# A change to a kernel

A Trainium2 kernel in raw Bass. Each change is traced through the code before it is run; then its result is given, and at the end why.

## The inputs

From the reference program:

~~~python
D_MODEL = 1024
BATCH = 1
SEQ = 512
DEPTH = 1
HEAD_DIM = 64
ATTN_GROUPS = ((128, 1), (512, 4), (2048, 16))
N_GROUPS = len(ATTN_GROUPS)
ATTN_HEADS_PER_GROUP = 4
ATTN_GROUP_WIDTH = ATTN_HEADS_PER_GROUP * HEAD_DIM
Q_BLOCK = 128
ROPE_THETA = 10000.0
RWKV_HEADS = 8
RWKV_WIDTH = RWKV_HEADS * HEAD_DIM
DECAY_LORA = 32
ICLR_LORA = 32
GATE_LORA = 96
RWKV_GN_EPS = 64e-5
D_FF = 4 * D_MODEL
PLE_DIM = 256
NORM_EPS = 1e-6
ATTN_QKV_COLS = 3 * N_GROUPS * ATTN_GROUP_WIDTH
RWKV_SPLITS = (RWKV_WIDTH, 2 * RWKV_WIDTH, 3 * RWKV_WIDTH,
               3 * RWKV_WIDTH + DECAY_LORA, 3 * RWKV_WIDTH + DECAY_LORA + ICLR_LORA)
RWKV_COLS = 3 * RWKV_WIDTH + DECAY_LORA + ICLR_LORA + GATE_LORA
GATE_COLS = 2 * D_MODEL
IN_COLS = ATTN_QKV_COLS + RWKV_COLS + GATE_COLS
N_HEADS = 8
HEAD_DIM_2 = D_MODEL // (2 * N_HEADS)
V_DIM = 2 * HEAD_DIM_2
ATT_QK_WIDTH = N_HEADS * 2 * HEAD_DIM_2
ATT_V_WIDTH = N_HEADS * V_DIM
ROPE_DIM = HEAD_DIM_2 // 4
ROPE_THETA_2 = 500000.0
def setup_inputs(seed=0):
    out = dict(first_inputs(seed))
    for name, value in second_inputs(seed + 1).items():
        if name != "x":
            out[name + "_2"] = value
    return out
def setup_inputs(seed=0):
    import zlib
    import numpy as np
    out = dict(_drawn_inputs(seed))
    spreads = {}
    factors = {'rwkv_k_k': 6.808,
     'rwkv_k_a': 3.651,
     'rwkv_ln_w': 4.302,
     'rwkv_ln_b': 4.075,
     'mix_post_norm': 4.126,
     'ffn_pre_norm': 4.496,
     'ffn_post_norm': 4.948,
     'ple_post_norm': 5.343,
     'norm_attn_g_2': 7.651,
     'lam_q1_2': 8.0,
     'lam_k1_2': 8.0,
     'lam_q2_2': 7.937,
     'lam_k2_2': 5.943,
     'subln_g_2': 8.0,
     'norm_mlp_g_2': 4.869,
     'final_norm_g_2': 2.877}
    for name, (base, spread) in spreads.items():
        noise = np.random.default_rng([zlib.crc32(name.encode()), seed]).standard_normal(out[name].shape)
        drawn = base * np.exp(spread * noise) if base else spread * noise
        out[name] = __import__('jax').numpy.asarray(drawn.astype(out[name].dtype))
    for name, factor in factors.items():
        out[name] = (out[name] * factor).astype(out[name].dtype)
    return out
~~~

## The kernel

This version passes the check below. Parts that the changes do not touch are left out, as marked.

~~~python
from contextlib import ExitStack, contextmanager
import numpy as np
import concourse.bass as bass
from concourse import mybir
F32 = mybir.dt.float32
F32R = mybir.dt.float32r
I32 = mybir.dt.int32
ALU = mybir.AluOpType
ACT = mybir.ActivationFunctionType
P = 128
T = 512
D = 1024
KT = D // P
NT = T // P
# ... lines 15 to 20 left out
N_RWKV = 14
U_QKV = 0
U_LORA = U_QKV + N_QKV
U_RKV = U_LORA + 2
U_GATE = U_LORA + N_RWKV
U_UP = U_GATE + 2 * KT
# ... lines 27 to 30 left out
U_STEP = U_HEADS + 3
U_GATE2 = U_STEP + 32
N_EARLY = 6
U_OUT2 = U_GATE2 + 2 * KT - N_EARLY
# ... lines 35 to 40 stand in the diff
O_OUT = O_GATE + 2 * KT
O_FFN = O_OUT + KT
O_PLE = O_FFN + 48
O_HEADS = O_PLE + KT
# ... lines 45 to 50 stand in the diff
    if n == 7:
        kind = ("gate", 2 + qt)
    elif qt < 3:
        kind = ("head", 3 * (n + 1) + qt)
    elif n < 4:
        kind = ("pool", n)
# ... lines 57 to 64 stand in the diff
    return min((FILL_AHEAD + sum(FILL.values()) * hp + before) // KT, 2 * KT)
POST_NORMS = (1, 3, 4, 7)
INPUTS = (0, 2, None, 5, 6)
# ... lines 68 to 77 left out
MATS = ("ident", "ones", "head_ones", "head_mean")
SCAN_MASKS = ("pair_lower", "pair_upper", "before", "upto", "lvl1", "lvl2", "lvl3", "lvl4", "lvl5")
LAM_INIT = 0.8 - 0.6 * float(np.exp(-0.0))
def shape_constants():
# ... lines 82 to 92 left out
    row, col = i[:, None], i[None, :]
# ... lines 94 to 102 left out
    scan_masks = np.concatenate([m[n] for n in SCAN_MASKS], 1)
# ... lines 104 to 118 left out
    small = np.zeros((P, 68))
# ... lines 120 to 133 left out
    def do(self, instruction, name="chain"):
# ... lines 135 to 148 left out
        before = dict(self.count)
# ... lines 150 to 156 left out
def build(nc, a):
    ctx = ExitStack()
    with ctx:
        sems = {}
        def S(name):
            if name not in sems:
                sems[name] = ctx.enter_context(nc.semaphore(name))
            return sems[name]
        def sbuf(stack, name, shape, dt=F32):
            return stack.enter_context(nc.sbuf_tensor(name, shape, dt))
        h = sbuf(ctx, "h", [P, KT, T])
        raw = [sbuf(ctx, f"raw{i}", [P, KT, P]) for i in range(RING)]
        WH = [sbuf(ctx, f"w_high{i}", [P, KT, P], F32R) for i in range(RING)]
        WL = [sbuf(ctx, f"w_low{i}", [P, KT, P], F32R) for i in range(RING)]
        UH = sbuf(ctx, "u_high", [P, KT, T], F32R)
        UL = sbuf(ctx, "u_low", [P, KT, T], F32R)
        par = sbuf(ctx, "params", [P, N_PARAMS])
        mats = sbuf(ctx, "mats", [P, len(MATS) * P])
        small = sbuf(ctx, "small", [P, 68])
        rstd = sbuf(ctx, "rstd", [P, T])
        acc = sbuf(ctx, "acc", [P, T])
        roots = sbuf(ctx, "roots", [P, 2 * NT])
        sq = sbuf(ctx, "sq", [P, T])
        tmp = [sbuf(ctx, f"tmp{i}", [P, T]) for i in range(2)]
        PS = ctx.enter_context(nc.psum_tensor("PS", [P, 8, 512], F32))
        M = {n: mats[:, i * P:(i + 1) * P] for i, n in enumerate(MATS)}
        def col(name, j=0):
            return par[:, PARAM_COLS[name] + j:PARAM_COLS[name] + j + 1]
        def over(m, n=NT):
            return m.unsqueeze(1).to_broadcast([P, n, P])
        def blk(x):
            return x.rearrange("p (a b) -> p a b", b=P)
# ... lines 189 to 207 left out
        smask = sbuf(rw, "scan_masks", [P, len(SCAN_MASKS) * P])
        K_ = {n: smask[:, i * P:(i + 1) * P] for i, n in enumerate(SCAN_MASKS)}
        lora_w = sbuf(rw, "lora_w", [P, 512])
        lora_g = sbuf(rw, "lora_g", [P, 512])
# ... lines 212 to 251 left out
        aT = sbuf(b2, "attn_out2", [P, KT, T])
# ... lines 253 to 260 left out
        lamw = sbuf(b2w, "lam_work", [P, 8])
# ... lines 262 to 266 left out
        st2 = sbuf(b2w, "stats2", [P, 2, 8])
        pz, pa, pb = (sbuf(b2w, n, [P, 16 + T]) for n in ("pool_in", "pool_sum_a", "pool_sum_b"))
        b2p = ExitStack()
        DH = sbuf(b2p, "pool_high", [P, 4, T], F32R)
# ... lines 271 to 281 left out
        z_dram = nc.dram_tensor("z_spill", (N_RWKV, P, T), F32, kind="Internal").ap()
        gate_dram = nc.dram_tensor("gate_spill", (2 * KT, P, T), F32, kind="Internal").ap()
        def half_columns(x, l, half):
            return x.rearrange("p (q h b) -> p q h b", h=2, b=2 ** l)[:, :, half, :]
# ... lines 286 to 288 left out
            return S(f"out_evicted{o % 2}"), o // 2 + 1
        block = ctx.enter_context(nc.Block())
# ... lines 291 to 297 stand in the diff
                    sp.wait_ge(S("split_done"), g * RING + (s + 1 - RING))
                    sp.dma_start(raw[s][:], groups[g, s]).then_inc(S(f"raw_in{s}"), 16)
            for u in range((N_UNITS // RING) * RING, N_UNITS):
                sp.wait_ge(S("split_done"), u + 1 - RING)
                sp.dma_start(raw[u % RING][:], a["w"][u]).then_inc(S(f"raw_in{u % RING}"), 16)
            sp.wait_ge(S("stored"), 16 * KT)
        @block.gpsimd
        def _(pool):
            lane = Lane(pool, S, "pool")
            def split(s, arrived, free):
# ... lines 308 to 311 left out
                lane.do(nc.gpsimd.tensor_scalar(flat(WH[s][:]), flat(raw[s][:]), 1.0, 0.0, ALU.mult, ALU.add),
# ... lines 313 to 341 left out
        def _(pe):
            def mm(out, lhsT, rhs, start=True, stop=True):
                return nc.tensor.matmul(out, lhsT, rhs, start=start, stop=stop)
            def product(out, s, slices, high, low, wait_slice=None, start=True, stop=True, after_slice=None):
# ... lines 346 to 356 left out
            def unit(u, o, high, low, wait_slice=None, after_slice=None):
                pe.wait_ge(S("split_done"), u + 1)
                if u == U_STEP + POOLW_STEP + 1:
                    pe.wait_ge(S("pool_copied"), KT)
                if o >= 2:
                    pe.wait_ge(*evicted(o - 2))
                product(PS[:, o % 2, :], u % RING, ALL, high, low, wait_slice, after_slice=after_slice)\
                    .then_inc(S("units_done"), 1)
            class Filler:
                def __init__(self, u, o, n):
                    self.u, self.o, self.left, self.k = u, o, n * KT, 0
                def slices(self, n):
                    for _ in range(min(n, self.left)):
                        if self.k == 0:
                            pe.wait_ge(S("split_done"), self.u + 1)
                            pe.wait_ge(*evicted(self.o - 2))
                        x = product(PS[:, self.o % 2, :], self.u % RING, [(self.k, self.k)], UH, UL,
                                    start=self.k == 0, stop=self.k == KT - 1)
                        self.k, self.left = self.k + 1, self.left - 1
                        if self.k == KT:
                            x.then_inc(S("units_done"), 1)
                            self.k, self.u, self.o = 0, self.u + 1, self.o + 1
# ... lines 379 to 389 left out
            def keep_clock(n):
                for _ in range(n):
                    mm(PS[:, 2, 0:P], M["ones"], M["ones"])
            def spread(n):
                pe.wait_ge(S("diag_ready"), n + 1)
                mm(PS[:, 3, :], M["ones"], acc[:]).then_inc(S("rms_spread"), 1)
            def post_norm(n):
                keep_clock(10)
                pe.wait_ge(S("squares_summed"), KT * (POST_NORMS.index(n) + 1))
                sum_tokens(acc[:], True, True).then_inc(S("norm_summed"), 1)
# ... lines 400 to 403 left out
            def first_units(u, o, n, squares):
# ... lines 405 to 409 left out
                unit(u, o, UH, UL, lambda k: pe.wait_ge(S("u_low"), KT * INPUTS.index(n) + k + 1), add_squares)
                add_squares(KT - 1)
                unit(u + 1, o + 1, UH, UL, None, lambda k: spread(n) if k == 3 else None)
            def input_split(n):
                return lambda k: pe.wait_ge(S("u_low"), KT * n + k + 1)
            def after_qkv(o):
                pe.wait_ge(*evicted(o))
                if o < 12:
                    if o >= 2:
                        pe.wait_ge(S("roped"), o - 1)
                    mm(PS[:, 2 + o % 2, :], rot1[:], tmp[o % 2][:]).then_inc(S("rotated"), 1)
                else:
                    i = o - 12
                    if i >= 2:
                        pe.wait_ge(S("v_token"), i - 1)
                    for t in range(NT):
# ... lines 426 to 432 stand in the diff
                elif o > 1:
                    unit(U_QKV + o, O_QKV + o, UH, UL)
# ... lines 435 to 437 left out
            def scores(i):
                r, n = i // 4, i % 4
                half, row = n // 2, 64 * (n % 2)
# ... lines 441 to 446 left out
                for g in range(3):
                    q = aq[row:row + 64, 2 * g + half, r::4]
# ... lines 449 to 452 left out
            def turn_probs(i):
# ... lines 454 to 456 left out
                for j in range(6):
                    x = nc.tensor.transpose(PS[:, 4 + j // 4, (j % 4) * P:(j % 4 + 1) * P],
                                            sp1[i % 2][:, j * P:(j + 1) * P], M["ident"])
                x.then_inc(S("probs_turned"), 1)
            def values(i):
# ... lines 462 to 467 left out
                for j in range(6):
                    g, t = (0, j) if j < 4 else (j - 3, r)
# ... lines 470 to 485 stand in the diff
                pe.wait_ge(S("k_squared"), hp + 1)
                mm(PS[:, 2, :], M["head_ones"], sq[:]).then_inc(S("k_summed"), 1)
            def bonus_and_gate(hp):
# ... lines 489 to 505 stand in the diff
                    if n == 2:
                        pe.wait_ge(S("lora_used"), 3 * hp + 2)
# ... lines 508 to 511 left out
                    for t in range(NT):
                        x = nc.tensor.transpose(PS[:, bank, t * P:(t + 1) * P], src[:, t * P:(t + 1) * P], M["ident"])
                    x.then_inc(S("turned"), 1)
                def tokens(banks, lhsT, rhs, signal):
                    for t in range(NT):
                        b = slice(t * P, (t + 1) * P)
                        for e in range(2):
                            r = slice(64 * e, 64 * e + 64)
                            x = mm(PS[:, banks[e], b], lhsT[r, b], rhs[r, b])
                            if signal and t == NT - 1:
# ... lines 522 to 612 left out
                mm(PS[:, 5, :], M["head_mean"], FK[:]).then_inc(S("mean_done"), 1)
                gates.slices(FILL["mean"])
                pe.wait_ge(S("y_squared"), hp + 1)
                mm(PS[:, 4, :], M["head_mean"], sq[:]).then_inc(S("var_done"), 1)
# ... lines 617 to 631 left out
            for m in range(KT):
                unit(U_OUT + m, O_OUT + m, MH, ML,
                     (lambda k: pe.wait_ge(S("merged_low"), k + 1)) if m == 0 else None)
            post_norm(1)
            def feed_forward(U, O, norm, squares, high, low, hid):
                for half in range(2):
                    u, o = U + 32 * half, O + 24 * half
                    if half == 0:
                        first_units(u, o, norm, squares)
                        for j in range(2, 4):
                            unit(u + j, o + j, UH, UL)
# ... lines 643 to 654 stand in the diff
                                        start=w == 0, stop=w == 1).then_inc(S("units_done"), 1)
            feed_forward(U_FFN, O_FFN, 2, t8, FH, FL, 0)
            post_norm(3)
            for m in range(KT):
                unit(U_PLE + m, O_PLE + m, UH, UL, input_split(2) if m == 0 else None)
            post_norm(4)
            def after_heads(c, o):
# ... lines 662 to 664 left out
                src = tmp[o % 2]
                if c % 3 < 2:
                    x = mm(PS[:, 2, :], rot2[:], src[:])
                else:
                    for t in range(NT):
                        x = nc.tensor.transpose(PS[:, 2, t * P:(t + 1) * P], src[:, t * P:(t + 1) * P], M["ident"])
# ... lines 671 to 682 left out
            def turn_weights(i):
# ... lines 684 to 687 left out
                for j in range(qt + 1):
                    x = nc.tensor.transpose(PS[:, 3, j * P:(j + 1) * P], e2[i % 2][:, 0, j * P:(j + 1) * P], M["ident"])
                x.then_inc(S("weights_turned"), 1)
            def values2(i):
# ... lines 692 to 695 left out
                for j in range(qt + 1):
                    x = mm(PS[:, 6, qt * P:(qt + 1) * P], v2[n % 2][:, j, :], pt2[i % 2][:, j * P:(j + 1) * P],
                           j == 0, j == qt)
# ... lines 699 to 705 stand in the diff
                for m in range(KT):
                    pe.wait_ge(S("pooled_low"), m // 2 + 1)
                    if m == 0:
                        pe.wait_ge(*evicted(step_unit(POOLW_STEP - 1)[1]))
                        pe.wait_ge(*evicted(step_unit(POOLW_STEP - 2)[1]))
                    if m >= 2:
                        pe.wait_ge(S("pool_copied"), m - 1)
                    product(PS[:, m % 2, :], u % RING, [(m, m // 2)], DH, DL)\
                        .then_inc(S("pool_done") if m < KT - 1 else S("units_done"), 1)
            for o in range(3):
                if o == 0:
                    first_units(U_HEADS, O_HEADS, 5, t8)
                elif o > 1:
                    unit(U_HEADS + o, O_HEADS + o, UH, UL)
                after_heads(o, O_HEADS + o)
            for i in range(32 + 2):
# ... lines 722 to 724 left out
                if 1 <= i < 33:
                    (kind, c), o = step_unit(i - 1)
                    if kind == "head":
                        after_heads(c, o)
                if i < 32:
                    (kind, c), o = step_unit(i)
                    if kind == "pool_weights":
                        pool_products()
                    else:
                        unit(U_STEP + i, o, UH, UL)
                if 1 <= i < 33:
# ... lines 736 to 745 stand in the diff
            feed_forward(U_FFN2, O_FFN2, 6, aT, F2H, F2L, 32)
            post_norm(7)
        @block.scalar
        def _(act):
# ... lines 750 to 760 stand in the diff
            def split_high(n, m, gain, norm, squares=None):
                if gain:
                    f(UH[:, m, :], h[:, m, :], ACT.Identity, "u_high", scale=col(gain, m))
                else:
                    f(UH[:, m, :], h[:, m, :], ACT.Copy, "u_high")
                if norm is not None:
                    f(squares[:, m, :], h[:, m, :], ACT.Square, "squared")
            def square(src, norm, m):
                added = KT * POST_NORMS.index(norm) + m
                if added:
# ... lines 771 to 786 stand in the diff
                if i < 16:
                    p = 4 * (i % 2)
                    act.wait_ge(S("neg_max"), i + 1)
                    f(sp1[i % 2][:], sp1[i % 2][:], ACT.Exp, "exp1", scale=0.125, bias=st[:, p + 1:p + 2],
                      accum_out=st[:, p + 2:p + 3])
                if 1 <= i < 17:
# ... lines 793 to 795 left out
                    f(pt1[(i - 1) % 2][:], flat(PS[:, 4:6, :])[:, 0:768], ACT.Copy, "probs_copied")
                if i >= 2:
# ... lines 798 to 800 left out
                    f(oA[row, n // 2, r::4], PS[row, 6 + i % 2, 0:P], ACT.Copy, "o_copied")
                if i < N_RWKV:
                    act.wait_ge(*evicted(O_RWKV + i))
                    act.dma_start(z_dram[i], zs[i % 2][:]).then_inc(S(f"z_stored{i % 2}"), 16)
# ... lines 805 to 825 stand in the diff
                for j in range(stored[0], n):
                    act.wait_ge(*evicted(O_GATE + j))
                    act.dma_start(gate_dram[j], gs[j % 2][:]).then_inc(S(f"gate_stored{j % 2}"), 16)
                stored[0] = n
            def key_root(hp):
                act.wait_ge(S("kk_raw"), hp + 1)
                f(sq[:], kk, ACT.Square, "k_squared")
                act.wait_ge(S("k_summed"), hp + 1)
                f(sq[:], PS[:, 2, :], ACT.Sqrt, "k_root")
            def decays(hp):
                act.wait_ge(S("lora_done"), 3 * hp + 1)
                f(wsum, PS[:, 4, :], ACT.Sigmoid, "lora_used", bias=col("w0", hp))
                act.wait_ge(S("lora_done"), 3 * hp + 2)
                f(aa, PS[:, 5, :], ACT.Sigmoid, "lora_used", bias=col("a0", hp))
# ... lines 840 to 897 left out
            for m in range(2):
                f(PH[:, m, :], pf[:, m, :], ACT.Copy, "p_high")
# ... lines 900 to 907 left out
            def squash_gates(m):
                for j in range(2):
                    b = 2 * (m % 2) + j
                    act.wait_ge(S(f"gate_in{b}"), 16 * (m // 2 + 1))
                    f(gin[b][:], gin[b][:], ACT.Sigmoid, "gate_ready")
# ... lines 913 to 927 stand in the diff
                f(t8[:, m, :], PS[:, (O_OUT + m) % 2, :], ACT.Copy, lane.leaves(O_OUT + m))
            root(1)
            def feed_forward(U, O, high, hid, dst, norm):
                highs = high[:].rearrange("p (g j) t -> p g j t", j=4)
                outs = dst[:].rearrange("p (g j) t -> p g j t", j=2)
                for half in range(2):
                    o = O + 24 * half
                    with lane.loop(4, {"chain": 4, "hidden_high": 4}) as g:
                        for j in range(4):
                            act.wait_ge(S(f"out_evicted{(o + j) % 2}"), g * 2 + ((o + j) // 2 + 1))
                            f(tmp[j % 2][:], tmp[j % 2][:], ACT.Square)
                            f(highs[:, g, j, :], tmp[j % 2][:], ACT.Copy, "hidden_high")
                o += 16
                with lane.loop(4, {"squared": 2}) as g:
                    for j in range(2):
                        act.wait_ge(S(f"out_evicted{(o + j) % 2}"), g + ((o + j) // 2 + 1))
                        act.wait_ge(S("squares_summed"), g * 2 + (KT * POST_NORMS.index(norm) + j))
# ... lines 945 to 953 left out
            act.dma_start(pos[:], a["positions"].to_broadcast([P, T])).then_inc(S("block2_in"), 16)
            act.dma_start(rot2[:], a["rot2"]).then_inc(S("block2_in"), 16)
            act.dma_start(causal[:], a["causal"]).then_inc(S("block2_in"), 16)
            for j in range(4):
                act.dma_start(lam4[:, j, :], a[f"lam{j}"].to_broadcast([P, HD])).then_inc(S("block2_in"), 16)
# ... lines 959 to 963 left out
            with lane.loop(2, {"out_evicted0": 2, "out_evicted1": 2, "squared": 4}) as g:
                for j in range(4):
                    act.wait_ge(S("units_done"), g * 4 + (U_PLE + j + 1))
                    f(tmp[j % 2][:], PS[:, j % 2, :], ACT.Sigmoid, lane.leaves(O_PLE + j))
                    act.wait_ge(S("e_new"), g * 4 + (j + 1))
                    act.wait_ge(S("squares_summed"), g * 4 + (KT * POST_NORMS.index(4) + j))
                    f(sq[:], t8v[:, g, j, :], ACT.Square, "squared")
            root(4)
            act.wait_ge(S("lam_dots"), 2)
            f(lamw[:, 2:4], lamw[:, 0:2], ACT.Exp, "lam_exp")
            act.wait_ge(S("angles"), 2)
            f(table2[:, T:2 * T], table2[:, T:2 * T], ACT.Sin, "table2")
            f(table2[:, 0:T], table2[:, 0:T], ACT.Sin, "table2")
            for m in range(KT):
# ... lines 978 to 983 stand in the diff
                    act.wait_ge(S("neg_max2"), i + 1)
# ... lines 985 to 990 stand in the diff
                            act.wait_ge(S("pool_done"), m + 1)
# ... lines 992 to 1001 stand in the diff
                    f(gates2[:, g, :], gates2[:, g, :], ACT.Sigmoid, "gated")
                if 1 <= i < 33:
# ... lines 1004 to 1007 left out
                    f(pt2[(i - 1) % 2][:, 0:n], PS[:, 3, 0:n], ACT.Copy, "weights_copied")
                if i >= 2 and i % 4 == 1:
                    n = (i - 2) // 4
# ... lines 1011 to 1018 stand in the diff
                        act.wait_ge(*evicted(O_GATE2 + 2 * m + j - N_EARLY))
                        f(tmp[j][:], tmp[j][:], ACT.Sigmoid, "gated")
                act.wait_ge(S("merged"), KT + m + 1)
                f(M2H[:, m, :], gates2[:, 2 * m, :] if 2 * m < N_EARLY else tmp[0][:], ACT.Copy, "merged_high")
            for m in range(KT):
                act.wait_ge(*evicted(O_OUT2 + m))
                split_high(4, m, "mlp2", 6, aT)
# ... lines 1026 to 1031 left out
        def _(dve):
            lane = Lane(dve, S, "dve")
            def tt(out, x, y, op, name="chain"):
                lane.do(nc.vector.tensor_tensor(out, x, y, op), name)
            def ts(out, x, s1, op1, name="chain", s2=None, op2=ALU.bypass):
                if s2 is None:
                    lane.do(nc.vector.tensor_scalar(out, x, s1, None, op1), name)
                else:
                    lane.do(nc.vector.tensor_scalar(out, x, s1, s2, op1, op2), name)
            def stt(out, x, s, y, op1, op2, name="chain"):
                lane.do(nc.vector.scalar_tensor_tensor(out=out, in0=x, scalar=s, in1=y, op0=op1, op1=op2), name)
            def copy(out, x, name="chain"):
                lane.do(nc.vector.tensor_copy(out, x), name)
            def recip(out, x):
                lane.do(nc.vector.reciprocal(out, x))
            MUL, ADD, SUB = ALU.mult, ALU.add, ALU.subtract
# ... lines 1048 to 1071 left out
            def evict(o, u, dst):
                dve.wait_ge(S("units_done"), u + 1)
                tt(dst, PS[:, o % 2, :], rstd[:], MUL, lane.leaves(o))
# ... lines 1075 to 1115 left out
            for m in range(2):
                dve.wait_ge(S("o_high"), m + 1)
                tt(OL[:, m, :], oA[:, m, :], OH[:, m, :].bitcast(F32), SUB, "o_low")
# ... lines 1119 to 1123 left out
            ts(omka[:], par[:, PARAM_COLS["k_a"]:PARAM_COLS["k_a"] + 4], -1.0, MUL, s2=1.0, op2=ADD)
            def shift(b, j, out, n):
                dve.wait_ge(S(f"z_in{b}"), 16 * n)
                tt(tmp[0][:], zp[b][:, 0:T], zp[b][:, 1:T + 1], SUB)
                stt(out, tmp[0][:], col("mu", j), zp[b][:, 1:T + 1], MUL, ADD, "shifted")
            taken = [0]
            def take_gates(n):
                for j in range(taken[0], n):
                    if j >= 2:
# ... lines 1133 to 1138 stand in the diff
                return x.rearrange("p (c t) -> p c t", c=8)
            def rkv(hp):
                shift(1, 4 + hp, ks, hp + 2)
                if hp:
                    dve.wait_ge(S("wu_done"), 2 * hp)
                ts(kk, ks, col("k_k", hp), MUL, "kk_raw")
                shift(0, hp, rs, hp + 2)
                shift(2, 8 + hp, vs[:], hp + 1)
            def sum_decay(hp):
                dve.wait_ge(S("lora_used"), 3 * hp + 1)
                lane.do(nc.vector.tensor_tensor_scan(
                    ip, flat(restart[:]), wsum, 0.0, MUL, ADD), "decay_summed")
            def adjust_k(hp):
                dve.wait_ge(S("lora_used"), 3 * hp + 2)
                ts(tmp[0][:], aa, col("k_a", hp), MUL, s2=omka[:, hp:hp + 1], op2=ADD)
                tt(ks, ks, tmp[0][:], MUL)
# ... lines 1155 to 1175 left out
            def finish_pair(hp):
                dve.wait_ge(S("y_root"), hp + 1)
                recip(sq[:], sq[:])
                tt(tmp[0][:], tmp[0][:], sq[:], MUL)
                ts(tmp[0][:], tmp[0][:], col("ln_w", hp), MUL, s2=col("ln_b", hp), op2=ADD)
                tt(tmp[0][:], tmp[0][:], bonus[:], ADD)
                if hp < 3:
                    bonuses(hp + 1)
                tt(tmp[1][:], tmp[0][:], gt[:], MUL, "y_final")
                dve.wait_ge(S("y_high"), hp + 1)
# ... lines 1186 to 1191 stand in the diff
            weigh_rk(0)
            scale_a(0)
            scale_b()
# ... lines 1195 to 1197 left out
            take_gates(FILL_AHEAD // KT)
            for hp in range(4):
                dve.wait_ge(S("turned"), 4 * hp + 3)
                copy(Vt[:], blk(PS[:, 5, :]), "token_d")
                dve.wait_ge(S("turned"), 4 * hp + 4)
                copy(Kt[:], blk(PS[:, 4, :]), "token_d")
# ... lines 1204 to 1211 left out
                    lane.ahead(nc.vector.tensor_tensor(lt, blk(PS[:, 3 + 2 * e, :]), over(K_["before"]), MUL),
                               "lower_masked")
                    dve.wait_ge(S("lower_masked"), n + 1)
                    lane.ahead(nc.vector.tensor_tensor(x, x, over(M["ident"]), ADD), "x_started")
                    dve.wait_ge(S("lower_masked"), n + 2)
                    tt(y, lt, over(K_["pair_upper"]), MUL)
                    lane.ahead(nc.vector.tensor_tensor(y, y, over(M["ident"]), ADD), "inverse_ready")
# ... lines 1219 to 1252 left out
                    lane.ahead(nc.vector.tensor_tensor(g, g, over(M["ident"], 3), ADD), "chunks_ready")
# ... lines 1254 to 1309 left out
            def feed_forward(U, O, low, high, dst, hid, norm, add_first):
# ... lines 1311 to 1313 left out
                for half in range(2):
                    u, o = U + 32 * half, O + 24 * half
                    with lane.loop(4, {"out_evicted0": 2, "out_evicted1": 2, "hidden_low": 4}) as g:
                        for j in range(4):
# ... lines 1318 to 1320 left out
                            dve.wait_ge(S("hidden_high"), g * 4 + (hid + 16 * half + j + 1))
# ... lines 1322 to 1356 left out
            for j in range(2):
                lane.do(nc.vector.tensor_tensor_reduce(
                    out=lam4[:, 2 * j, :], in0=lam4[:, 2 * j, :], in1=lam4[:, 2 * j + 1, :], scale=1.0, scalar=0.0,
                    op0=MUL, op1=ADD, accum_out=lamw[:, j:j + 1]), "lam_dots")
            plev = ple[:].rearrange("p (g j) t -> p g j t", j=4)
            t8v = t8[:].rearrange("p (g j) t -> p g j t", j=4)
            lane.do(nc.vector.memset(acc[:], 0.0))
            with lane.loop(2, {"e_new": 4, "squares_summed": 4}) as g:
                for j in range(4):
                    dve.wait_ge(S(f"out_evicted{j % 2}"), g * 2 + ((O_PLE + j) // 2 + 1))
                    tt(t8v[:, g, j, :], tmp[j % 2][:], plev[:, g, j, :], MUL, "e_new")
                    dve.wait_ge(S("squared"), g * 4 + (KT * 4 + j + 1))
                    tt(acc[:], acc[:], sq[:], ADD, "squares_summed")
            norm_scale(4)
            dve.wait_ge(S("lam_exp"), 1)
            tt(lamw[:, 4:5], lamw[:, 2:3], lamw[:, 3:4], SUB)
# ... lines 1373 to 1378 stand in the diff
                if c % 3 == 2:
                    copy(v2[n % 2][:], blk(PS[:, 2, :]), "head_input")
                else:
                    tt(rt2[:], tmp[o % 2][:], cosv, MUL)
                    tt(tmp[o % 2][:], PS[:, 2, :], sinv, MUL)
# ... lines 1384 to 1398 stand in the diff
                finish_head(o, O_HEADS + o)
            for i in range(32 + 2):
                n, qt = i // 4, i % 4
                if i < 32:
# ... lines 1403 to 1406 left out
                    for c in range(2):
                        lane.do(nc.vector.tensor_tensor_reduce(
                            out=e2[p][:, c, 0:w], in0=PS[:, 4 + c, 0:w], in1=causal[:, T - w:T], scale=1.0,
                            scalar=NEG, op0=ADD, op1=ALU.max, accum_out=st2[:, p, c:c + 1]), "masked2")
                    ts(st2[:, p, 2:4], st2[:, p, 0:2], -0.125, MUL, "neg_max2")
                if 1 <= i < 33:
# ... lines 1413 to 1419 stand in the diff
                    dve.wait_ge(S("exp2"), 2 * i)
                    recip(st2[:, p, 6:8], st2[:, p, 4:6])
                    tt(st2[:, p, 7:8], st2[:, p, 7:8], lamw[:, 5:6], MUL)
                    ts(e2[p][:, 1, 0:w], e2[p][:, 1, 0:w], st2[:, p, 7:8], MUL)
                    stt(e2[p][:, 0, 0:w], e2[p][:, 0, 0:w], st2[:, p, 6:7], e2[p][:, 1, 0:w], MUL, ADD, "weights2")
                if i < 32:
                    (kind, c), o = step_unit(i)
                    if kind == "head":
                        evict(o, U_STEP + i, tmp[o % 2][:])
                    elif kind == "gate":
# ... lines 1430 to 1441 stand in the diff
                else:
# ... lines 1443 to 1449 stand in the diff
                o = O_OUT2 + m
                dve.wait_ge(S("units_done"), U_OUT2 + m + 1)
                tt(h[:, m, :], h[:, m, :], PS[:, o % 2, :], ADD, lane.leaves(o))
# ... lines 1453 to 1461 left out
def kernel(**inputs):
# ... lines 1463 to 1466 left out
    def unit(w, c, n=P):
        w = w[:, c:c + n]
        if n < P:
            w = np.concatenate([w, np.zeros((D, P - n), w.dtype)], 1)
        return w.reshape(KT, P, P).transpose(1, 0, 2)
# ... lines 1472 to 1481 left out
        for half in range(2):
# ... lines 1483 to 1496 left out
    for i in range(32):
        kind, c = step_unit(i)[0]
# ... lines 1499 to 1527 left out
~~~

## The check

Each version is built for the chip and then run in the instruction-level simulator with its race detector on. The run must end, and the outputs must be finite and agree with the reference within bounds. A version can fail by a data race, a semaphore race, a deadlock, NaN or inf, wrong values, a read of memory that it has not written, or a refusal by the build. The simulator fills memory that was never written with NaN and refuses most reads of bytes that still belong to an earlier tile. The race detector takes semaphore waits and drains, with what follows from them, as order. Queue order serves between TensorE's matmuls and transposes, except in the row-tile case below; on another engine it does not order a compute instruction's write after an earlier compute instruction's read, whatever the distance. It also counts as data races, when nothing orders them, two engines on one PSUM bank and 32-partition quadrant, reads included; two matmuls from different row tiles of one tiling mode into one bank and quadrant; and two Pool instructions in which different Q7 cores both read or both write the same 16 partitions, the cores being counted from each operand's start partition. A wait on an engine's compute instruction covers its earlier compute instructions. Most reads of SBUF or PSUM bytes last written under another tensor's name are refused, padding included.

## Change 1, to the kernel above

~~~diff
--- before.py
+++ after.py
@@ -35,6 +35,7 @@
 U_FFN2 = U_OUT2 + KT
 N_UNITS = U_FFN2 + 64
 RING = 4
+START_CLOCK = 24
 O_QKV = 0
 O_RWKV = O_QKV + N_QKV
 O_GATE = O_RWKV + N_RWKV
@@ -45,6 +46,7 @@
 O_GATE2 = O_HEADS + 3 + 31
 O_OUT2 = O_GATE2 + 2 * KT - N_EARLY
 O_FFN2 = O_OUT2 + KT
+POOL_SPLIT_STEPS = (7, 11, 15, 19)
 POOLW_STEP = 19
 def step_unit(i):
     n, qt = i // 4, i % 4
@@ -57,8 +59,8 @@
     else:
         kind = ("pool_weights", 0) if n == 4 else ("gate", n - 5)
     return kind, O_HEADS + 3 + i - (i > POOLW_STEP)
-FILL_AHEAD = 16
-FILL = {"lower": 8, "mv": 1, "wu": 1, "chunks": 6, "states": 6, "y": 2, "mean": 2, "var": 2}
+FILL_AHEAD = 24
+FILL = {"lower": 7, "mv": 1, "wu": 1, "chunks": 6, "states": 6, "y": 2, "mean": 2, "var": 1}
 def gates_done(hp, place):
     names = list(FILL)
     before = sum(FILL[n] for n in names[:names.index(place) + 1])
@@ -291,7 +293,10 @@
         @block.sync
         def _(sp):
             groups = a["w"][0:(N_UNITS // RING) * RING].rearrange("(g s) p k n -> g s p k n", s=RING)
-            for s in range(RING):
+            sp.dma_start(raw[0][:], a["w"][0]).then_inc(S("raw_in0"), 16)
+            for m in range(1, KT, 2):
+                sp.dma_start(h[:, m, :], a["x"][:, m, :]).then_inc(S(f"x_in{m}"), 16)
+            for s in range(1, RING):
                 sp.dma_start(raw[s][:], a["w"][s]).then_inc(S(f"raw_in{s}"), 16)
             with sp.Fori(1, N_UNITS // RING, 1) as g:
                 for s in range(RING):
@@ -426,7 +431,8 @@
                         src = tmp[o % 2][:, t * P:(t + 1) * P] if i < 2 else tmp[o % 2][:, t::4]
                         x = nc.tensor.transpose(PS[:, 4 + o % 2, t * P:(t + 1) * P], src, M["ident"])
                     x.then_inc(S("v_turned"), 1)
-            pe.wait_ge(S("consts_in"), 48)
+            pe.wait_ge(S("consts_in"), 32)
+            keep_clock(START_CLOCK)
             for o in range(N_QKV):
                 if o == 0:
                     first_units(U_QKV, O_QKV, 0, aq)
@@ -470,16 +476,18 @@
                     x = mm(out, av[:, t, g, n * 64:(n + 1) * 64], pt1[i % 2][:, j * P:(j + 1) * P],
                            j == 0, j == 5)
                 x.then_inc(S("o_done"), 1)
+            gates = Filler(U_GATE, O_GATE, 2 * KT)
             for i in range(16 + 2):
                 if i < 16:
                     scores(i)
                 if i < N_RWKV:
                     unit(U_LORA + i, O_RWKV + i, UH, UL)
+                elif i < 16:
+                    gates.slices(4)
                 if 1 <= i < 17:
                     turn_probs(i - 1)
                 if i >= 2:
                     values(i - 2)
-            gates = Filler(U_GATE, O_GATE, 2 * KT)
             def lora(bank, w, x, rows, hp):
                 mm(PS[:, bank, :], w[rows, hp * P:(hp + 1) * P], x[rows, :]).then_inc(S("lora_done"), 1)
             def key_norm(hp):
@@ -489,17 +497,16 @@
                 pe.wait_ge(S("rk_ready"), hp + 1)
                 mm(PS[:, 6, :], M["head_ones"], tmp[1][:]).then_inc(S("rk_summed"), 1)
                 lora(7, lora_g, lg, slice(0, 96), hp)
-            gates.slices(KT)
+            gates.slices(6)
             pe.wait_ge(S("lora_in"), 2)
             pe.wait_ge(S("scan_consts_in"), 64)
             pe.wait_ge(S("o_copied"), 16)
             lora(4, lora_w, la, slice(0, 32), 0)
             lora(5, lora_w, la, slice(32, 64), 0)
-            gates.slices(2)
             key_norm(0)
-            gates.slices(2)
+            gates.slices(5)
             bonus_and_gate(0)
-            gates.slices(FILL_AHEAD - KT - 4)
+            gates.slices(FILL_AHEAD - 8 - 6 - 5)
             for hp in range(4):
                 for n, (src, bank) in enumerate(((FA, 2), (FB, 3), (vs, 5), (FK, 4))):
                     pe.wait_ge(S("scaled"), 4 * hp + (1, 2, 2, 4)[n])
@@ -643,12 +650,14 @@
                         units_loop(u + 4, o + 4, 12, UH, UL)
                     else:
                         units_loop(u, o, 16, UH, UL)
-                    pe.wait_ge(S("hidden_low"), hid + 16 * (half + 1))
+                    pe.wait_ge(S("hidden_low"), hid + 16 * half + 8)
                     u, o = u + 16, o + 16
                     with pe.Fori(0, 4, 1) as g:
                         for j in range(2):
                             pe.wait_ge(S(f"out_evicted{(o + j) % 2}"), g + (o + j) // 2)
                             for w in range(2):
+                                if j == 0 and w == 1:
+                                    pe.wait_ge(S("hidden_low"), hid + 16 * (half + 1))
                                 pe.wait_ge(S("split_done"), g * 4 + (u + 2 * j + w + 1))
                                 product(PS[:, (o + j) % 2, :], (u + 2 * j + w) % RING,
                                         [(k, 8 * w + k) for k in range(KT)], high, low,
@@ -699,7 +708,14 @@
                 x.then_inc(S("a_done"), 1)
             def head_sum(n):
                 pe.wait_ge(S("a_squared"), n + 1)
-                mm(PS[:, 7, :], M["ones"], sq[:]).then_inc(S("a_summed"), 1)
+                if n:
+                    pe.wait_ge(S("a_scaled"), n)
+                for t in range(NT):
+                    x = mm(PS[:, 7, t:t + 1], sq[:, t * P:(t + 1) * P], M["ones"][:, 0:1])
+                x.then_inc(S("a_summed"), 1)
+            def head_spread(n):
+                pe.wait_ge(S("a_diag"), n + 1)
+                mm(PS[:, 7, :], M["ones"], acc[:]).then_inc(S("a_spread"), 1)
             def pool_products():
                 u = U_STEP + POOLW_STEP
                 pe.wait_ge(S("split_done"), u + 1)
@@ -736,10 +752,15 @@
                     turn_weights(i - 1)
                 if i >= 2:
                     values2(i - 2)
-                    if i % 4 == 1:
-                        head_sum((i - 2) // 4)
-            for g in range(N_EARLY, 2 * KT):
-                unit(U_GATE2 + g - N_EARLY, O_GATE2 + g - N_EARLY, UH, UL)
+                if i >= 6 and i % 4 == 2:
+                    head_sum((i - 6) // 4)
+                if i >= 7 and i % 4 == 3:
+                    head_spread((i - 7) // 4)
+            head_sum(7)
+            unit(U_GATE2, O_GATE2, UH, UL)
+            head_spread(7)
+            for g in range(1, 2 * KT - N_EARLY):
+                unit(U_GATE2 + g, O_GATE2 + g, UH, UL)
             for m in range(KT):
                 unit(U_OUT2 + m, O_OUT2 + m, M2H, M2L,
                      (lambda k: pe.wait_ge(S("merged_low"), KT + k + 1)) if m == 0 else None)
@@ -750,11 +771,11 @@
             lane = Lane(act, S, "act")
             def f(out, in_, func, name="chain", **more):
                 lane.do(nc.scalar.activation(out, in_, func, **more), name)
-            act.dma_start(h[:, 0:4, :], a["x"][:, 0:4, :]).then_inc(S("x_in0"), 16)
             act.dma_start(par[:], a["params"]).then_inc(S("consts_in"), 16)
-            act.dma_start(small[:], a["small"]).then_inc(S("consts_in"), 16)
-            act.dma_start(h[:, 4:8, :], a["x"][:, 4:8, :]).then_inc(S("x_in1"), 16)
             act.dma_start(mats[:], a["mats"]).then_inc(S("consts_in"), 16)
+            for m in range(0, KT, 2):
+                act.dma_start(h[:, m, :], a["x"][:, m, :]).then_inc(S(f"x_in{m}"), 16)
+            act.dma_start(small[:], a["small"]).then_inc(S("small_in"), 16)
             act.dma_start(table1[:], a["table1"]).then_inc(S("table1_in"), 16)
             act.dma_start(rot1[:], a["rot1"]).then_inc(S("table1_in"), 16)
             act.dma_start(masks1[:], a["masks1"]).then_inc(S("masks1_in"), 16)
@@ -771,16 +792,17 @@
                     act.wait_ge(S("squares_summed"), added)
                 f(sq[:], src, ACT.Square, "squared")
             def root(n):
+                if n == 0:
+                    act.wait_ge(S("small_in"), 16)
                 f(roots[:, 0:NT], small[:, 4:4 + NT], ACT.Sqrt)
                 act.wait_ge(S("norm_summed"), n + 1)
                 f(roots[:, 0:NT], PS[:, 4:8, 0], ACT.Sqrt, "rooted", scale=1.0 / D, bias=small[:, 1:2])
                 if n not in POST_NORMS:
                     act.wait_ge(S("rms_spread"), n + 1)
                     f(rstd[:], PS[:, 3, :], ACT.Copy, "rstd_ready")
-            act.wait_ge(S("consts_in"), 48)
-            for m in range(KT):
-                if m % 4 == 0:
-                    act.wait_ge(S(f"x_in{m // 4}"), 16)
+            act.wait_ge(S("consts_in"), 32)
+            for m in range(KT):
+                act.wait_ge(S(f"x_in{m}"), 16)
                 split_high(0, m, "mix_pre", 0, aq)
             root(0)
             for i in range(16 + 2):
@@ -805,21 +827,22 @@
             for m in range(2):
                 f(OH[:, m, :], oA[:, m, :], ACT.Copy, "o_high")
             act.wait_ge(S("o_low"), 2)
-            act.dma_start(smask[:], a["scan_masks"]).then_inc(S("scan_consts_in"), 16)
-            act.dma_start(lora_w[0:32, :], a["w2"]).then_inc(S("scan_consts_in"), 16)
-            act.dma_start(lora_w[32:64, :], a["a2"]).then_inc(S("scan_consts_in"), 16)
-            act.dma_start(lora_g[0:96, :], a["g2"]).then_inc(S("scan_consts_in"), 16)
             for i in range(2):
                 act.wait_ge(S(f"z_stored{i}"), 16 * (N_RWKV // 2))
             def load_z(j, b):
                 act.dma_start(zp[b][:, 1:T + 1], z_dram[j]).then_inc(S(f"z_in{b}"), 16)
             def load_rkv(hp):
-                for b in range(3):
+                for b in range(3 if hp else 2):
                     if hp or b < 2:
                         act.wait_ge(S("shifted"), b + 1 if hp == 0 else 3 * hp + (1, 0, 2)[b])
                     load_z(2 + 3 * hp + b, b)
             load_z(0, 0)
             load_z(1, 1)
+            load_z(4, 2)
+            act.dma_start(lora_w[0:32, :], a["w2"]).then_inc(S("scan_consts_in"), 16)
+            act.dma_start(lora_w[32:64, :], a["a2"]).then_inc(S("scan_consts_in"), 16)
+            act.dma_start(lora_g[0:96, :], a["g2"]).then_inc(S("scan_consts_in"), 16)
+            act.dma_start(smask[:], a["scan_masks"]).then_inc(S("scan_consts_in"), 16)
             load_rkv(0)
             stored = [0]
             def store_gates(n):
@@ -913,15 +936,15 @@
             load_gates(0)
             load_gates(1)
             squash_gates(0)
-            squash_gates(1)
-            for m in range(KT):
+            for m in range(KT):
+                if m + 1 < KT:
+                    squash_gates(m + 1)
                 act.wait_ge(S("units_done"), U_UP + m + 1)
                 f(ple[:, m, :], PS[:, 4 + 3 * (m % 2), :], ACT.Copy, "ple_copied")
                 act.wait_ge(S("merged"), m + 1)
                 f(MH[:, m, :], gin[2 * (m % 2)][:], ACT.Copy, "merged_high")
                 if m + 2 < KT:
                     load_gates(m + 2)
-                    squash_gates(m + 2)
             for m in range(KT):
                 act.wait_ge(S("units_done"), U_OUT + m + 1)
                 square(PS[:, (O_OUT + m) % 2, :], 1, m)
@@ -978,6 +1001,9 @@
                 updated(2, m)
                 split_high(3, m, "attn2", 5, t8)
             root(5)
+            def head_root(n):
+                act.wait_ge(S("a_summed"), n + 1)
+                f(roots[:, 0:NT], PS[:, 7, 0:NT], ACT.Sqrt, "a_root", scale=1.0 / P, bias=small[:, 1:2])
             for i in range(32 + 2):
                 if i < 32:
                     p, n = i % 2, P * (i % 4 + 1)
@@ -985,6 +1011,10 @@
                     for c in range(2):
                         f(e2[p][:, c, 0:n], e2[p][:, c, 0:n], ACT.Exp, "exp2", scale=0.125,
                           bias=st2[:, p, 2 + c:3 + c], accum_out=st2[:, p, 4 + c:5 + c])
+                if i in POOL_SPLIT_STEPS:
+                    j = POOL_SPLIT_STEPS.index(i)
+                    act.wait_ge(S("pool_diff"), j + 1)
+                    f(DH[:, j, :], pz[:, 16:16 + T], ACT.Copy, "pool_high")
                 if i == POOLW_STEP:
                     for m in range(KT):
                         if m < KT - 1:
@@ -992,10 +1022,6 @@
                         else:
                             act.wait_ge(S("units_done"), U_STEP + POOLW_STEP + 1)
                         f(poolT[:, m, :], PS[:, m % 2, :], ACT.Identity, "pool_copied", scale=col("pool_scale", m))
-                if 1 <= i < 33 and step_unit(i - 1)[0][0] == "pool":
-                    j = step_unit(i - 1)[0][1]
-                    act.wait_ge(S("pool_diff"), j + 1)
-                    f(DH[:, j, :], pz[:, 16:16 + T], ACT.Copy, "pool_high")
                 if 1 <= i < 33 and step_unit(i - 1)[0][0] == "gate":
                     (_, g), o = step_unit(i - 1)
                     act.wait_ge(*evicted(o))
@@ -1011,8 +1037,10 @@
                     act.wait_ge(S("a_done"), 4 * n + 4)
                     f(aT[:, n, :], PS[:, 6, :], ACT.Copy, "a_copied")
                     f(sq[:], aT[:, n, :], ACT.Square, "a_squared")
-                    act.wait_ge(S("a_summed"), n + 1)
-                    f(sq[:], PS[:, 7, :], ACT.Sqrt, "a_root", scale=1.0 / P, bias=small[:, 1:2])
+                if i >= 6 and i % 4 == 2:
+                    head_root((i - 6) // 4)
+                    f(st2[:, 0, 0:1], small[:, 0:1], ACT.Exp)
+            head_root(7)
             for m in range(KT):
                 for j in range(2):
                     if 2 * m + j >= N_EARLY:
@@ -1133,6 +1161,7 @@
                         dve.wait_ge(S(f"gate_stored{j % 2}"), 16 * (j // 2))
                     evict(O_GATE + j, U_GATE + j, gs[j % 2][:])
                 taken[0] = n
+            take_gates(1)
             shift(0, 12, la[:], 1)
             shift(1, 13, lg[:], 1)
             def ch(x):
@@ -1186,6 +1215,7 @@
                 tt(YL[:, hp, :], tmp[1][:], YH[:, hp, :].bitcast(F32), SUB, "rwkv_out")
                 take_gates(gates_done(hp, "var"))
             rkv(0)
+            take_gates(2)
             normalize_k(0)
             sum_decay(0)
             adjust_k(0)
@@ -1373,6 +1403,14 @@
             ts(lamw[:, 5:6], lamw[:, 4:5], LAM_INIT, ADD, s2=-1.0, op2=MUL)
             ts(lamw[:, 6:7], col("subln"), 1.0 - LAM_INIT, MUL)
             update_all("ple_post", 3, "attn2", 5)
+            def head_diag(n):
+                dve.wait_ge(S("a_root"), n + 1)
+                recip(roots[:, NT:2 * NT], roots[:, 0:NT])
+                tt(blk(acc[:]), over(M["ident"]), roots[:, NT:2 * NT].unsqueeze(2).to_broadcast([P, NT, P]), MUL,
+                   "a_diag")
+            def head_scale(n):
+                dve.wait_ge(S("a_spread"), n + 1)
+                stt(aT[:, n, :], aT[:, n, :], lamw[:, 6:7], PS[:, 7, :], MUL, MUL, "a_scaled")
             def finish_head(c, o):
                 n = c // 3
                 dve.wait_ge(S("head_turned"), c + 1)
@@ -1384,15 +1422,17 @@
                     tt((q2, k2)[c % 3][n % 2][:], rt2[:], tmp[o % 2][:], ADD, "head_input")
             for z in (pz, pa, pb):
                 lane.do(nc.vector.memset(z[:, 0:16], 0.0))
-            def pool_windows(j):
-                cur, w = pz, (2, 4, 8, 16)[j]
-                for l in range(j + 1):
-                    nxt = (pa, pb)[l % 2]
-                    tt(nxt[:, 16:16 + T], cur[:, 16:16 + T], cur[:, 16 - 2 ** l:16 - 2 ** l + T], ADD)
-                    cur = nxt
-                tt(cur[:, 16:32], cur[:, 16:32], small[:, 4 + 16 * j:20 + 16 * j], MUL)
-                ts(cur[:, 32:16 + T], cur[:, 32:16 + T], 1.0 / w, MUL)
-                tt(pz[:, 16:16 + T], cur[:, 16:16 + T], pz[:, 16:16 + T], SUB, "pool_diff")
+            def pool_windows(j, part):
+                out = (pa, pb)[j % 2]
+                for l in ((0, 1), (2, 3), (), ())[part]:
+                    if l <= j:
+                        cur, nxt = (pz if l == 0 else (pa, pb)[(l - 1) % 2]), (pa, pb)[l % 2]
+                        tt(nxt[:, 16:16 + T], cur[:, 16:16 + T], cur[:, 16 - 2 ** l:16 - 2 ** l + T], ADD)
+                if part == 2:
+                    tt(out[:, 16:32], out[:, 16:32], small[:, 4 + 16 * j:20 + 16 * j], MUL)
+                    ts(out[:, 32:16 + T], out[:, 32:16 + T], 1.0 / (2, 4, 8, 16)[j], MUL)
+                if part == 3:
+                    tt(pz[:, 16:16 + T], out[:, 16:16 + T], pz[:, 16:16 + T], SUB, "pool_diff")
             dve.wait_ge(S("table2"), 2)
             for o in range(3):
                 evict(O_HEADS + o, U_HEADS + o, tmp[o % 2][:])
@@ -1413,7 +1453,8 @@
                     (kind, c), o = step_unit(i - 1)
                     if kind == "head":
                         finish_head(c, o)
-                    if kind == "pool":
+                    if i in POOL_SPLIT_STEPS:
+                        c = POOL_SPLIT_STEPS.index(i)
                         dve.wait_ge(S("pool_high"), c + 1)
                         tt(DL[:, c, :], pz[:, 16:16 + T], DH[:, c, :].bitcast(F32), SUB, "pooled_low")
                     p, w = (i - 1) % 2, P * ((i - 1) % 4 + 1)
@@ -1430,12 +1471,15 @@
                         evict(o, U_STEP + i, gates2[:, c, :])
                     elif kind == "pool":
                         evict(o, U_STEP + i, pz[:, 16:16 + T])
-                        pool_windows(c)
-                if i >= 2 and i % 4 == 1:
-                    n = (i - 2) // 4
-                    dve.wait_ge(S("a_root"), n + 1)
-                    recip(sq[:], sq[:])
-                    stt(aT[:, n, :], aT[:, n, :], lamw[:, 6:7], sq[:], MUL, MUL)
+                if 3 <= i < 3 + 16:
+                    pool_windows((i - 3) // 4, (i - 3) % 4)
+                if i >= 6 and i % 4 == 2:
+                    head_diag((i - 6) // 4)
+                if i >= 7 and i % 4 == 3:
+                    head_scale((i - 7) // 4)
+            head_diag(7)
+            evict(O_GATE2, U_GATE2, tmp[0][:])
+            head_scale(7)
             for m in range(KT):
                 if 2 * m < N_EARLY:
                     x, y = gates2[:, 2 * m, :], gates2[:, 2 * m + 1, :]
@@ -1443,7 +1487,8 @@
                     x, y = tmp[0][:], tmp[1][:]
                     for j in range(2):
                         g = 2 * m + j - N_EARLY
-                        evict(O_GATE2 + g, U_GATE2 + g, (x, y)[j])
+                        if g:
+                            evict(O_GATE2 + g, U_GATE2 + g, (x, y)[j])
                 dve.wait_ge(S("gated"), 2 * m + 2)
                 merge(m, KT, x, y, aT[:, m, :], poolT[:, m, :], M2H, M2L)
             for m in range(KT):
~~~

### Trace

1. Diff by hunk.
 - Constants: START_CLOCK 24, POOL_SPLIT_STEPS, FILL_AHEAD 24, FILL lower 7 and var 1.
 - SP: raw0 first, odd h slices on x_in{m}.
 - PE start: consts_in 32, keep_clock into bank 2.
 - PE attention: gate slices at i = 14, 15, then slices of 6, 5, 5.
 - Feed-forward: two-stage hidden_low wait.
 - Second block PE: head_sum (four [P,1] columns of bank 7), new head_spread reading acc, new loop positions and tail.
 - ACT: even h slices, small_in, z and scan constant loads reordered, squash_gates moved, head_root on roots, pool split moved, and an Exp into st2[:, 0, 0:1].
 - DVE: take_gates(1) and (2), head_diag, head_scale, pool_windows in parts, early evict of O_GATE2 into tmp[0].

2. Fill counts. The new sum is 7+1+1+6+6+2+2+1 = 26, and 24 + 4*26 = 128 = 16*KT. The old one was 16 + 4*28 = 128. Before the pairs, PE does 4+4+6+5+5 = 24 slices. Both totals agree.

3. Could take_gates(2) block a product it needs? Unit 1 of the gates ends after 16 slices; 14 are done before key_norm(0). key_norm(0) needs k_squared, which needs kk_raw, and `rkv(0)` gives it before `take_gates(2)`. Unit 2 starts after evicted(O_GATE), supplied by take_gates(1). No cycle there. take_gates(3) waits on gate_stored0 for j = 2; the early store_gates calls on ACT are left out.

4. Start loads. x_in0..7 each receive one DMA of 16 and ACT waits for each slice before split_high. small is first needed on ACT in root(0), which waits small_in 16. PE and ACT wait for both consts_in DMAs (32). Any consts_in wait in left-out lines is not visible. keep_clock reads only mats and writes bank 2, whose next printed writer is also PE. Closed on printed lines.

5. z loads. load_z(4, 2) goes into zp[2], and load_rkv(0) now loads only 2 and 3 into b = 0, 1. z_in2 reaches 16 once for hp = 0, as `shift(2, 8 + hp, vs[:], hp + 1)` needs. Both z_stored waits still precede it.

6. squash_gates(m+1) in iteration m uses buffers loaded by load_gates(m+1) in iteration m-1, or before the loop for m = 0. The last is m = 6 with index 7. The load of m+2 follows the MH copy of the same gin pair. Closed.

7. Feed-forward. The first product reads k = 0..7, covered by hid+16*half+8. At j = 0, w = 1 the full count is awaited before slices 8..15, and j = 1 follows that. Closed.

8. Pool parts. pz is evicted at i = 3, parts run at i = 3, 4, 5, 6, and pool_diff 1 comes at 6. ACT copies to DH at 7; DVE waits pool_high 1 at 7 before it evicts into pz at 7. The last, j = 3, runs 15..18 and splits at 19. For j = 3 the final buffer is pb, matching (pa, pb)[3 % 2]. PE's pool products wait pooled_low, and ACT's DH copy precedes its POOLW loop. Closed.

9. Bank 7, acc and roots. ACT squares head 0 at i = 5, PE sums at 6, ACT roots at 6, DVE builds acc at 6, PE spreads at 7, DVE scales at 7. head_sum(n) waits a_scaled n, so bank 7 and acc have been read. The next head_root comes after that head_sum, so roots has been read by recip. Column matmuls each start afresh; by the Trainium skill's "PSUM — Partial Sum Buffer", clearing written bits keeps data, so earlier columns survive. sq is rewritten at i = 9, after a_root's wait on a_summed. In the loop n runs 0..6, and 7 is in the tail. Closed.

10. The added `f(st2[:, 0, 0:1], small[:, 0:1], ACT.Exp)` runs on ACT at i = 6, 10, 14, 18, 22, 26, 30, as the last work of the iteration. Who else touches that word? DVE writes st2[:, p, c:c+1] by accum_out at every even i (p = 0), and reads it in neg_max2. ACT at i = 22 has waited neg_max2 23, so the DVE write and read of step 22 are before it. Is the DVE write of step 24 after it?

11. For i = 6: DVE at 7 waits `S("pool_high"), c + 1` = 1, incremented by ACT in its iteration 7, after the dummy Exp. So the DVE write at 8 is ordered. The same holds for 10 (11), 14 (15) and 18 (19).

12. For i = 22 there is no split step at 23. DVE at i = 23 waits exp2 2*23 = 46, which ACT reaches with its step 22 exponentials (two per step, 23 steps), issued before the dummy Exp. head_diag(4) at 22 waits a_root 5, also before the dummy. head_scale(4) at 23 waits a_spread 5, which rests on PE and a_diag, hence on that same a_root. The gate evict at 23 waits only units_done.

13. Could PE carry the order into DVE's step 24? In iteration 23 the printed head_spread needs only a_diag. The weights copy in ACT's iteration 22, for weights 21, stands before the dummy; values2(21) in PE's iteration 23 needs that copy. The copy for weights 22 is made in ACT's iteration 23, and its reader values2(22) stands in PE's iteration 24, after the score work. a_copied and a_squared 5 come from ACT's iteration 21. Nothing printed needs a later ACT instruction. The waits in front of DVE's masked reduction, and inside turn_weights and the scores, are left out; their natural needs (scores ready, e2 turned, bank 3 copied) do not demand ACT's step 23.

14. Same question at i = 26: DVE at 27 waits exp2 54, again ACT's exponentials of step 26 before the dummy, and DVE writes st2[:, 0, 0:1] at 28. Again unordered. After i = 30 no masked reduction with p = 0 follows.

15. Tail. evict(O_GATE2) fills tmp[0] before the m = 0..2 merges; whether merge uses tmp as scratch is in left-out lines. ACT's Sigmoid for that gate comes only after merged for m = 0..2. roots is rewritten by root(6) after merged waits, so after head_diag(7).

16. Weighing: printed lines close the reorderings, the pool parts and the head norm chain. The throwaway Exp's write into st2[:, 0, 0:1] at steps 22 and 26 meets DVE's accumulator write two steps later with no printed order. The forecast is a write-write data race in SBUF, with the remaining doubt in the few left-out waits.

Verdict before the run: it fails with a data race (chance of passing: 35 in 100).

### Result

The version failed with a data race.

~~~text
RaceCondition: Single-core race (core 0)
WRITE(stats2) without proper synchronization with prior op WRITE(stats2) which is Activation instruction #526, but this WRITE is only synchronized with Activation instructions through #525.
Prior Instruction I-8828 : ACT Activation wait:S[a_root]>=5 out=[dt.float32@stats2_set:[[16, 128], [1, 1]]] in=[dt.float32@small_set:[[68, 128], [1, 1]], 0, 1, 0] func=ActivationFunctionType.Exp  update:S[act_chain]++1
Current Instruction I-11875 : DVE TENSOR_TENSOR_REDUCE_ADD_MAX wait:S[weights_turned]>=23 out=[dt.float32@exp2_0_set:[[1024, 128], [1, 128]], dt.float32@stats2_set:[[16, 128], [1, 1]]] in=[dt.float32@PS_set+2048:[[4096, 128], [1, 128]], dt.float32@causal_set+384:[[512, 128], [1, 128]], -1000000000000000000000000000000, 1] isa_opcode=174 verify=True op_name=TENSOR_TENSOR_REDUCE_ADD_MAX rd1_en=True subdim=0 shape=CustomDveShape.TTSS imm2=0.0 row=1 perf_max=0 stateful=False 
~~~

## Trying a fix

Steps 10 to 13 found it: the Exp behind `a_root` 5 is Activation #526, while DVE's step-24 accumulator write, waiting `weights_turned` 23, is ordered only through #525. The discarded output needs a word DVE never uses; `lamw[:, 7:8]` has no other printed user.

~~~diff
--- before.py
+++ after.py
@@ -1040,5 +1040,5 @@
                 if i >= 6 and i % 4 == 2:
                     head_root((i - 6) // 4)
-                    f(st2[:, 0, 0:1], small[:, 0:1], ACT.Exp)
+                    f(lamw[:, 7:8], small[:, 0:1], ACT.Exp)
             head_root(7)
             for m in range(KT):
~~~

The throwaway Exp stays at its seven steps but leaves `st2` to its real users, so steps 24 and 28 are both cured. Successive writes of column 7 are all ACT's, chained by its lane, and no space or semaphore count changes. Two doubts remain: a left-out use of that column, and a fault in the tail after step 24, likely around `merge` and the early `evict(O_GATE2, U_GATE2, tmp[0][:])`. A pass is favoured. Chance of passing: 85 in 100.

The patched version passed the check.

The run confirms that with the Exp's output in `lamw[:, 7:8]` no race remains and the tail passes; the patched version was not run on a chip. It cures the fault and adds no order: the Exp stays at all seven steps and nothing is given up. That ACT's lane chains these writes, and that no left-out line uses column 7, were guesses at left-out lines. No second place to mend shows.

## Why change 1 failed

The check's rule decides: two writers of one word on different engines need an order, by waits or drains, that covers the earlier write, even when nobody wants its value; a wait on that write or on a later compute instruction of its engine covers it. Before the change no printed ACT instruction wrote columns 0 or 1 of `st2`; they were DVE's alone, and ACT's `accum_out` went to columns 4 and 5.

The Trainium skill's page "Trainium Architecture — The Big Picture" says that engines run in parallel and synchronize only through semaphores, so the order is missing on a chip too. A late Exp landing between the accumulator write and `neg_max2` would change the softmax shift; whether that would occur, or alter the output noticeably, is not run.

The trace in hindsight. The forecast of a data race was right. Steps 10 to 13 decided it, and they hold. The message, naming step 22 first, agrees with step 11's closure of 6, 10, 14 and 18. It also settles step 13's doubt for step 24: the left-out waits do not reach the Exp. Step 14's pair, 26 against 28, was not reached in the failing version; the patched version moves that write as well. Steps 3, 4 and 15 left doubts on left-out lines (`store_gates`, other `consts_in` waits, `merge` scratch); the patched version keeps those changes and passed.

To carry over. When a change adds a throwaway instruction, treat its output as a real write: find every other read or write of that word, its own engine's included (in PSUM, also other engines' accesses to the same bank and 32-partition quadrant and, for a throwaway matmul, matmuls from different row tiles of its tiling mode there), and check, for each trip, that the earlier access is ordered before the later one. Where the throwaway is the earlier one, a wait on it or on a later compute instruction of its engine serves; a wait on the instruction before it does not.
